# A change to a kernel

A Trainium2 kernel in raw Bass. Each change is traced through the code before it is run; then its result is given, and at the end why.

## The inputs

From the reference program:

~~~python
D_MODEL = 1024
BATCH = 1
SEQ = 256
DEPTH = 2
MEM_LEN = 256
EPS = 1e-6
Q_BLOCK = 128
A_HEADS = 8
A_QK_DIM = 64
A_V_DIM = 2 * A_QK_DIM
A_WIDTH = A_HEADS * A_V_DIM
B_WIDTH = D_MODEL // 2
CONV_W = 3
C_HEADS = 12
C_DIM = 128
C_WIDTH = C_HEADS * C_DIM
X_HEADS = 4
X_DIM = 128
X_WIDTH = X_HEADS * X_DIM
EVEN_MIX = A_WIDTH + B_WIDTH + X_WIDTH
ODD_MIX = C_WIDTH + X_WIDTH
EVEN_IN = 4 * A_WIDTH + 4 * B_WIDTH + 2 * X_WIDTH
ODD_IN = 4 * C_WIDTH + C_HEADS + 2 * X_WIDTH
DEPTH_2 = 1
GRID_W = 64
CTX_LEN = 256
HEAD_DIM = 64
ATTN_HEADS = 8
ATTN_KV_HEADS = 2
GQA_GROUP = ATTN_HEADS // ATTN_KV_HEADS
RET_HEADS = 8
ATTN_WIDTH = ATTN_HEADS * HEAD_DIM
KV_WIDTH = ATTN_KV_HEADS * HEAD_DIM
RET_WIDTH = RET_HEADS * HEAD_DIM
MIX_WIDTH = ATTN_WIDTH + RET_WIDTH
IN_PROJ_WIDTH = ATTN_WIDTH + 2 * KV_WIDTH + 4 * RET_WIDTH
FFN_HIDDEN = -(-8 * D_MODEL // (3 * 256)) * 256
N_MOD = 6
QBLOCK = 128
RET_CHUNK = 128
ROPE_BASE = 10000.0
ATTN_SCALE = HEAD_DIM ** -0.5
def setup_inputs(seed=0):
    out = dict(first_inputs(seed))
    for name, value in second_inputs(seed + 1).items():
        if name != "x":
            out[name + "_2"] = value
    return out
def setup_inputs(seed=0):
    import zlib
    import numpy as np
    out = dict(_drawn_inputs(seed))
    spreads = {}
    factors = {'e_norm_g': 3.112,
     'e_a_q_norm_g': 8.0,
     'e_a_k_norm_g': 8.0,
     'e_a_out_norm_g': 7.789,
     'e_b_conv_b': 8.0,
     'e_x_q_norm_g': 8.0,
     'e_x_k_norm_g': 8.0,
     'e_mem_norm_g': 8.0,
     'o_norm_g': 8.0,
     'o_c_q_norm_g': 8.0,
     'o_c_k_norm_g': 8.0,
     'o_x_q_norm_g': 8.0,
     'o_x_k_norm_g': 8.0,
     'o_mem_norm_g': 8.0,
     'g_post_mix_2': 200.0,
     'g_pre_ffn_2': 86.31,
     'g_post_ffn_2': 190.879,
     'q_norm_g_2': 64.0,
     'k_norm_g_2': 64.0,
     'ctx_2': 3.382,
     'c_ctx_2': 3.86,
     'b_mod_2': 8.0,
     'g_pre_mix_2': 8.0,
     'ret_decay_fwd_2': 8.0,
     'ret_decay_bwd_2': 8.0}
    for name, (base, spread) in spreads.items():
        noise = np.random.default_rng([zlib.crc32(name.encode()), seed]).standard_normal(out[name].shape)
        drawn = base * np.exp(spread * noise) if base else spread * noise
        out[name] = __import__('jax').numpy.asarray(drawn.astype(out[name].dtype))
    for name, factor in factors.items():
        out[name] = (out[name] * factor).astype(out[name].dtype)
    return out
~~~

## The kernel

This version passes the check below. Parts that the changes do not touch are left out, as marked.

~~~python
import math
from contextlib import ExitStack
import numpy as np
import concourse.bass as bass
from concourse import mybir
F32 = mybir.dt.float32
F32R = mybir.dt.float32r
ACT = mybir.ActivationFunctionType
ALU = mybir.AluOpType
AX = mybir.AxisListType
P = 128
D = 1024
T = 256
NT = T // P
KT = D // P
CW = 512
SUBK = 2
RAWK = 2
RAW_SLOTS, SPLIT_SLOTS, LEAD = 6, 4, 3
EPS = 1e-6
LAM_INIT = 0.8 - 0.6 * math.exp(-0.3 * 0)
FFN = 2816
EVEN_Y, ODD_Y, MIX_Y = 2048, 2048, 1024
# ... lines 24 to 37 left out
    pos = np.arange(T).reshape(NT, P).T.astype(np.float32)
    parts["expo"] = np.concatenate([pos + 1, T - pos, T - 1 - pos, pos], axis=1)
    at, out = 0, []
# ... lines 41 to 44 left out
    first = np.concatenate(out, axis=1)
# ... lines 46 to 48 left out
    tok = np.arange(T)
# ... lines 50 to 55 left out
    return first, ret, np.ascontiguousarray(np.concatenate([cc, ss], axis=1))
class Step:
    def __init__(self, kind, panel=None, sub=None, h=None, src=None, dst=None, waits=(), xn=None, ready=None,
                 key=None, scale=None, bias=None, half=None, tile=None, gs=None, c=None, h_evac=None, gate=None,
                 gate_tile=None, tiles=None, prev_s=None, part=None, what=None, after=0, rows=0, chunk=None,
                 u=None, ctx=None, prev=None, mod_read=None, bias_done=None, which=None, mod_sb=None,
                 v_evac=None, g=None, rope_done=None, qfb=None, prev_o=None, qkT_sb=None, m_ready=None,
                 am_ready=None, ret_sb=None, gate_ready=None, first=None, sq_ready=None, both=False, summed=None, q=0):
        self.kind, self.on, self.free = kind, {}, {}
        self.panel, self.sub, self.h, self.src, self.dst, self.waits = panel, sub, h, src, dst, waits
        self.xn, self.ready, self.key, self.scale, self.bias, self.half = xn, ready, key, scale, bias, half
        self.tile, self.gs, self.c, self.h_evac, self.gate = tile, gs, c, h_evac, gate
        self.gate_tile, self.tiles, self.prev_s, self.part = gate_tile, tiles, prev_s, part
        self.what, self.after, self.rows, self.chunk, self.u, self.ctx = what, after, rows, chunk, u, ctx
        self.prev, self.mod_read, self.bias_done, self.which, self.mod_sb = prev, mod_read, bias_done, which, mod_sb
        self.v_evac, self.g, self.rope_done, self.qfb, self.prev_o = v_evac, g, rope_done, qfb, prev_o
        self.qkT_sb, self.m_ready, self.am_ready, self.ret_sb = qkT_sb, m_ready, am_ready, ret_sb
        self.gate_ready, self.first, self.sq_ready = gate_ready, first, sq_ready
        self.both, self.summed, self.q = both, summed, q
class Panel:
    def __init__(self, w, col, ncols, src, orient, kts):
        self.w, self.col, self.ncols, self.src, self.orient, self.kts = w, col, ncols, src, orient, kts
class Sub:
# ... lines 79 to 84 stand in the diff
class Head:
    def __init__(self, type, g, j, tile, ready, gain=None, rows=None, part=0, base=0, kT_sb=None):
        self.type, self.g, self.j, self.tile, self.ready = type, g, j, tile, ready
        self.gain, self.rows, self.part, self.base, self.kT_sb = gain, rows, part, base, kT_sb
# ... lines 89 to 91 left out
class Plan:
    def __init__(self):
        self.steps = []
        self.count = {}
        self.subs = []
        self.busy = {}
        self.acc_uses = 0
        self.src = {}
        self.tile_ready = {}
        self.later = {}
        self.pos = 0
# ... lines 103 to 105 left out
        self.chunks = []
        self.pending = {}
        self.put_off = []
    def tick(self, st, *names):
        for n in names:
            self.count[n] = self.count.get(n, 0) + 1
            st.on[n] = self.count[n]
        if "ms_ready" in names and st.kind != "pv":
            st.ms_before, self.stat_ms = self.stat_ms, st.on["ms_ready"]
    def step(self, kind, **kw):
        st = Step(kind, **kw)
        self.steps.append(st)
        return st
    def uses(self, st, bank, by):
        st.free[bank] = self.busy.get(bank)
        self.busy[bank] = (by, st.on[by])
    def next_acc(self, st, by):
        st.acc = self.acc_uses % 2
# ... lines 124 to 126 left out
    def panel(self, w, col, ncols, src, evac, orient="tok", kts=KT, opened=False, order=None, put_off=False, heads_first=False, **kw):
        pan = Panel(w, col, ncols, src, orient, kts)
        pan.heads_first = heads_first
        ev = Step("evac_" + evac, panel=pan, **kw)
        ticks = {"norm": ("sq_ready", "ms_ready", "rstd_ready", "qk_evac"), "copy": ("v_evac",),
                 "gate": ("tanh_ready", "gate_ready"), "conv_h": ("v_evac",), "conv_c": ("conv_u",),
                 "conv_b": ("v_evac",), "conv_z": ("tanh_ready", "gate_ready"),
                 "resid": ("resid_done", "resid_done", "sq_ready", "sq_ready"), "forget": ("forget_sb",),
# ... lines 135 to 145 stand in the diff
        self.acc_uses += 1
        pan.done = 0
        pan.put_off = put_off
        if not opened:
            for a, b in order or [(0, kts)]:
                self.parts(pan, a, b)
        return ev
    def parts(self, pan, first, end):
        for k0 in range(first, end, SUBK):
            nk = min(SUBK, end - k0)
            first = pan.done == 0
            pan.done += nk
            waits = []
# ... lines 159 to 168 stand in the diff
                self.run_due(self.pos)
            if sub.last:
# ... lines 171 to 177 stand in the diff
                if scr_by:
                    self.uses(ev, "scr", scr_by)
                if pan.put_off:
# ... lines 181 to 187 stand in the diff
                        self.gated[k] = ev.on["gate_ready"]
                if ev.dst:
# ... lines 190 to 192 left out
                        self.tile_ready[k] = ev.on["y_ready"]
            self.run_due(self.pos)
            self.pos += 1
    def at(self, pos, make, rank=0):
        self.later.setdefault(max(pos, self.pos), []).append((rank, len(self.steps), make))
# ... lines 198 to 203 left out
    def norm_rows(self, src, dst, *waits, both=False, summed=None):
        st = self.step("rows_norm", src=src, dst=dst, waits=waits, both=both, summed=summed)
        if summed is None:
            self.tick(st, "sq_ready")
        self.tick(st, "ms_ready", "rstd_ready", "rows_ready")
        if both:
            self.tick(st, "rows_ready", "rows_act", "rows_act")
        if summed is None:
            self.uses(st, "scr", "sq_ready")
        return st
    def transposed(self, norm, key, scale, bias=None, pos=None, banks=("s0", "s1", "tp", "o")):
        def quarter(q):
            ready = [(n, norm.on[n] - 1 + q // 2 if norm.both else norm.on[n])
                     for n in ("rows_ready", "rows_act") if n in norm.on]
            st = self.step("rows_T", xn=norm.dst, ready=ready, key=key, scale=scale, bias=bias, q=q)
            self.tick(st, "rt_ps", "rt_hi", "rt_lo")
            if bias is not None:
                self.uses(st, "scr", "rt_lo")
# ... lines 222 to 228 stand in the diff
        for q in range(4):
            if pos is None:
                quarter(q)
            else:
                self.at(pos[q], lambda q=q: quarter(q), 1)
        def after(make):
# ... lines 235 to 240 stand in the diff
        self.pending[h.g] = self.pending.get(h.g, 0) + 1
        kind = h.type
# ... lines 243 to 246 left out
        def f2(transposes_due=0):
# ... lines 248 to 254 left out
            banks = ("s0", "s1") if kind == "A" else (f"s{h.n % 2}",)
# ... lines 256 to 258 left out
        def f3(part=0):
# ... lines 260 to 277 left out
                self.tile_ready[h.tile] = h.f4.on["y_ready"]
# ... lines 279 to 284 left out
            self.tile_ready[h.tile] = h.f5.on["y_ready"]
        def due(at, make, rank=0):
# ... lines 287 to 326 left out
                self.tile_ready[x.j] = st.on["y_ready"]
# ... lines 328 to 355 left out
    def residual(self):
        return [(n, self.count[n]) for n in ("resid_done", "post_done") if n in self.count]
    def load(self, what, after=0, rows=0):
        st = self.step("load", what=what, after=after, rows=rows)
        self.tick(st, "loaded_" + what)
        return st
    def mod(self, pos, chunk, ctx=False, gap=2):
        pos = max(pos, self.pos)
# ... lines 364 to 369 left out
        done = []
# ... lines 371 to 376 left out
        last = pos + (KT - 1) * stride
# ... lines 378 to 382 left out
        pos = max(pos, self.pos)
# ... lines 384 to 394 left out
def make_plan(stop=None):
    pl = Plan()
    def heads(kind, g, evs, base, n, tile0, gap=4, **kw):
        ready = [(s, e.on[s]) for e in evs for s in ("qk_evac", "v_evac") if s in e.on]
# ... lines 399 to 403 left out
    st = pl.norm_rows("g0", "g0", ("loaded_x0", 16), ("loaded_x1", 16), both=True)
# ... lines 405 to 407 left out
    W = "e_w_in"
# ... lines 409 to 437 left out
    ev = pl.panel(W, 5632, CW, "x", "conv_z", "col", tile=8)
    st = pl.step("conv", gate=ev.on["gate_ready"])
    pl.tick(st, "ytmp_ready", "yhi_ready", "y_ready")
    for k in range(8, 12):
        pl.tile_ready[k] = st.on["y_ready"]
    outs = [pl.panel("e_w_out", c * CW, CW, "y", "resid", kts=EVEN_Y // P, c=c, order=[(0, 8), (12, 16), (8, 12)])
            for c in range(2)]
# ... lines 445 to 449 left out
    st = pl.norm_rows("h", "gates", both=True, summed=outs)
# ... lines 451 to 453 left out
    pl.tile_ready = {}
    W = "o_w_in"
    pl.panel(W, 6144, 12, "x", "forget", "row")
    def forget_turn():
        st = pl.step("forget_turn")
# ... lines 459 to 463 left out
        st = pl.step("forget_sum")
# ... lines 465 to 474 left out
        st = pl.norm_rows("g2", "g2", ("loaded_ctx", 16))
# ... lines 476 to 503 left out
    V = "w_in_2"
# ... lines 505 to 510 stand in the diff
    if stop == 2:
# ... lines 512 to 514 left out
    pl.load("ret", after=pl.count["o_ps"])
    st = pl.norm_rows("h", "gates", both=True, summed=[o.panel.ev for o in outs])
# ... lines 517 to 523 stand in the diff
    q = pl.panel(V, 0, CW, "x", "normrope")
    pl.panel(V, 1792, CW, "side", "copy", dst=("g2", 1))
    v_evac = pl.count["v_evac"]
    def ctx_state():
        st = pl.step("ctx_state", v_evac=v_evac)
# ... lines 529 to 542 left out
        st = pl.step("gqa_kT", ready=[("rope_done", lat.on["rope_done"])])
# ... lines 544 to 550 left out
          pl.panel(V, 1280, CW, "x", "rope", dst=("g1", 1), put_off=True),
          pl.panel(V, 1792, CW, "x", "copy", dst=("g1", 2))]
# ... lines 553 to 559 stand in the diff
    pl.flush()
    for o in outs:
        pl.parts(o.panel, 4, 6)
    ret_out()
    for o in outs:
# ... lines 565 to 579 stand in the diff
        n = min(CW, FFN - j)
        slot = (j // CW) % 2
        a = pl.panel("w_ffn_in", j, n, "x", "ffa", "col", tile=4 * slot)
        pl.panel("w_ffn_in", FFN + j, n, "x", "ffb", "col", gate_tile=4 * slot, gate=a.on["gate_ready"],
# ... lines 584 to 592 stand in the diff
    ready = [("rope_done", rq[1].on["rope_done"]), ("v_evac", rq[2].on["v_evac"])]
    turned, queries, scores, out = {}, {}, {}, {}
    def ret_q():
        st = pl.step("ret_q", rope_done=pl.count["rope_done"])
# ... lines 597 to 617 left out
        st = pl.step("ret_norm", half=half, ret_sb=pl.count["ret_sb"])
# ... lines 619 to 621 left out
        st = pl.step("ret_out", half=half, gate_ready=pl.gated[4])
# ... lines 623 to 627 left out
            pl.tile_ready[k] = st.on["y_ready"]
# ... lines 629 to 639 left out
    for st in steps:
# ... lines 641 to 644 left out
        for n, kind, x in held:
# ... lines 646 to 658 left out
        elif st.kind in ("evac_normrope", "conv") or (st.kind == "evac_rope" and not st.panel.put_off) \
# ... lines 660 to 662 left out
def finish(pl):
    out = []
    n = len(pl.subs)
    made = 0
    def split():
        nonlocal made
        if made < n:
            out.append(Step("split", sub=pl.subs[made]))
# ... lines 671 to 678 stand in the diff
            split()
    out = late_halves(out)
    raws = []
    for st in out:
        if st.kind == "split":
            sub = st.sub
            if sub.k0 % RAWK == 0:
                nk = min(RAWK, sub.panel.kts - sub.k0)
# ... lines 687 to 697 left out
    pl.steps, pl.raws = out, raws
# ... lines 699 to 703 left out
qkT_ps qkT_sb s_ps s_rd mx_ready exp_ready p_ready PT_ps PT_sb o_ps on_ready oT_ps
# ... lines 705 to 711 stand in the diff
    pl = make_plan(stop)
    ctx = ExitStack()
    with ctx:
# ... lines 715 to 722 left out
        whi = sb("whi", [P, SPLIT_SLOTS, SUBK, CW], F32R)
        wlo = sb("wlo", [P, SPLIT_SLOTS, SUBK, CW], F32R)
        xhi, xlo = (sb(n, [P, KT, T], F32R) for n in ("xhi", "xlo"))
        side_at = place[0]
        shi = sb("shi", [P, KT, T], F32R)
        slo_at = place[0]
        slo = sb("slo", [P, KT, T], F32R)
# ... lines 730 to 737 left out
        gates = sb("gates", [P, 16, T])
        h_res = sb("h_res", [P, NT, D])
        pbuf = sb("pbuf", [P, 768])
        ptb = sb("ptb", [P, 512])
        qkT = sb("qkT", [P, 2, T])
        ytmp = sb("ytmp", [P, T])
        scr = sb("scr", [P, 1024])
# ... lines 745 to 765 left out
        mixsq = sb("mixsq", [P, 2, NT])
# ... lines 767 to 781 left out
        ident = const("ident")
        ones = const("tri", P, 2 * P)
        gflat = gates[:, :, :].rearrange("p k t -> p (k t)")
        rows_of = {"g0": g0[:, 0:2048].rearrange("p (t d) -> p t d", t=NT), "h": h_res[:, :, :],
                   "g2": g2[:, 0:2048].rearrange("p (t d) -> p t d", t=NT),
                   "gates": gflat[:, 0:2048].rearrange("p (t d) -> p t d", t=NT)}
# ... lines 788 to 802 left out
        mixed = g0[:, 0:2048].rearrange("p (t d) -> p t d", t=NT)
        post_gain = (g0[:, 2048:3072], g1[:, 0:1024])
        acc = ctx.enter_context(nc.psum_tensor("acc", [P, 4, CW], F32))
        spsum = ctx.enter_context(nc.psum_tensor("spsum", [P, 2, CW], F32))
        tp = ctx.enter_context(nc.psum_tensor("tp", [P, CW], F32))
        opsum = ctx.enter_context(nc.psum_tensor("opsum", [P, CW], F32))
        S = {n: ctx.enter_context(nc.semaphore(n)) for n in SEMS}
        def acc2(a, n=CW):
            return acc[:, 2 * a:2 * a + 2, 0:n]
        def acct(a, n=4):
            return acc[:, 2 * a:2 * a + 2, :].rearrange("p b (c t) -> p (b c) t", t=T)[:, 0:n, :]
        def bank_of(name):
            b = {"s0": spsum[:, 0, :], "s1": spsum[:, 1, :], "tp": tp[:, :], "o": opsum[:, :]}[name]
            return b.rearrange("p (k t) -> p k t", t=T)
        def operand(src, k):
            if src == "x":
                return xhi[:, k, :], xlo[:, k, :]
            if src == "side":
                return shi[:, k, :], slo[:, k, :]
            return (yhi[:, k, :], ylo[:, k, :]) if k < 16 else (zhi[:, k - 16, :], zlo[:, k - 16, :])
# ... lines 823 to 825 left out
        def scale_cols(key):
            if isinstance(key, int):
                return cols[:, key:key + 8]
            return {"mix_A": mcol["mix_A"][:, :], "ctx_A": mcol["ctx_A"][:, :], "ffn_A": mcol["ffn_A"][:, :],
                    "mix_B": modc[:, 0, 0:8], "ctx_B": modc[:, 1, 0:8], "ffn_B": modc[:, 0, 24:32]}[key]
# ... lines 831 to 836 left out
        def _(sp):
            for t in range(NT):
                sp.dma_start(rows_of["g0"][:, t, :], w["x"][0, t * P:(t + 1) * P, :]).then_inc(S[f"loaded_x{t}"], 16)
            for r in pl.raws:
# ... lines 841 to 843 left out
                src = w[r.w][r.row:r.row + r.nk * P, r.col:r.col + r.ncols].rearrange("(k p) n -> p k n", p=P)
# ... lines 845 to 847 left out
            for t in range(NT):
                sp.wait_ge(S[name], pl.count[name] - (t == 0 and name == "post_done"))
                sp.dma_start(out[0, t * P:(t + 1) * P, :], h_res[:, t, :]).then_inc(S["stored"], 16)
# ... lines 851 to 854 left out
        def _(pe):
            mm, tr = nc.tensor.matmul, nc.tensor.transpose
# ... lines 857 to 879 stand in the diff
                        o, a, z = acc[0:pan.ncols, 2 * pan.acc, 0:T], s.first and k == 0, s.last and k == s.nk - 1
                        wh, wl = (x[:, slot, k, 0:pan.ncols] for x in (whi, wlo))
# ... lines 882 to 897 stand in the diff
                tr(tp[:, 0:P], rows1, ident)
                mm(tp[:, P:P + 9], rows2, ident[0:9, 0:9], is_transpose=True).then_inc(S["cols_ps"], 1)
            def rows_T(st):
                wait(st.free[st.bank])
                for pair in st.ready:
                    wait(pair)
                bank = bank_of(st.bank)
                for k in range(2):
                    for t in range(NT):
                        kk = 2 * st.q + k
# ... lines 908 to 913 stand in the diff
                for pair in h.ready:
                    wait(pair)
# ... lines 916 to 921 left out
            def scores(st):
# ... lines 923 to 1097 left out
            def ret_out(st):
                pe.wait_ge(S["rn_ready"], st.on["rn_ready"])
                wait(st.free["tp"])
                for k in range(2):
                    for t in range(NT):
# ... lines 1103 to 1109 stand in the diff
                    "ret_out": ret_out}
            for st in pl.steps:
# ... lines 1112 to 1114 left out
        def _(act):
# ... lines 1116 to 1124 left out
            def wait(pair):
                if pair and pair[1] > 0:
                    act.wait_ge(S[pair[0]], pair[1])
            def link(ins):
                chain[0] += 1
                ins.then_inc(S["act_chain"], 1)
                act.wait_ge(S["act_chain"], chain[0])
            def raises(ins, st, name):
                ins.then_inc(S[name], 1)
            def stat(st, i):
                return pv_stat[:, i, :] if st.kind == "pv" else small[:, 3 * (st.on["rstd_ready"] % 3) + i, :]
# ... lines 1136 to 1144 left out
            def split(st):
                s = st.sub
                raw_wait(act, s.raw)
                if s.i >= SPLIT_SLOTS:
                    act.wait_ge(S["sub_done"], s.i - SPLIT_SLOTS + 1)
                n = s.panel.ncols
                nc.scalar.copy(whi[:, s.i % SPLIT_SLOTS, 0:s.nk, 0:n],
                               raw[:, s.raw.i % RAW_SLOTS, s.koff:s.koff + s.nk, 0:n]).then_inc(S["hi_ready"], 1)
# ... lines 1153 to 1168 left out
            def rows_T(st):
# ... lines 1170 to 1172 left out
                if st.bias is None:
# ... lines 1174 to 1176 left out
                    last.then_inc(S["rt_hi"], 1)
                    return
                wait(("mcol_done", st.ready_cols))
                b = scale_cols(st.bias)
                tmp = scr[:, st.q % 2 * CW:st.q % 2 * CW + CW].rearrange("p (k t) -> p k t", t=T)
                for dst in (hi, tmp):
                    if dst is tmp:
                        wait(st.free["scr"] if st.q == 0 else ("rt_lo", st.on["rt_lo"] - 2))
                    for k in range(2):
                        kk = 2 * st.q + k
# ... lines 1187 to 1192 stand in the diff
                    wait(("resid_done", st.on["resid_done"] - 1 + t))
                    if t == 1:
                        wait(("sq_ready", st.on["sq_ready"] - 1))
                    f(scr[:, 0:CW], h_res[:, t, st.c * CW:(st.c + 1) * CW], ACT.Square,
                      accum_out=mixsq[:, st.c, t:t + 1]).then_inc(S["sq_ready"], 1)
            def evac_norm(st):
                act.wait_ge(S["sub_done"], st.done)
                before_squares(st)
                f(scr[:, :].rearrange("p (t n) -> p t n", t=NT), acc2(st.acc), ACT.Square).then_inc(S["sq_ready"], 1)
# ... lines 1202 to 1346 left out
            def evac_mix(st):
                act.wait_ge(S["sub_done"], st.done)
                wait(st.free["scr"])
                f(scr[:, 0:CW], acc2(st.acc)[:, 0, :], ACT.Square, accum_out=mixsq[:, st.c, 0:1])\
                    .then_inc(S["sq_ready"], 1)
                wait(("v_evac", st.on["v_evac"] - 1))
                wait(("sq_ready", st.on["sq_ready"] - 1))
                f(scr[:, 0:CW], acc2(st.acc)[:, 1, :], ACT.Square, accum_out=mixsq[:, st.c, 1:2])\
                    .then_inc(S["sq_ready"], 1)
            def evac_ffb(st):
                wait(("ytmp_ready", st.on["ytmp_ready"]))
# ... lines 1358 to 1364 stand in the diff
                    "late_exp": late_exp, "g_q": g_q, "g_exps": g_exps, "g_PT": g_PT, "g_pv": g_pv, "PT": PT, "pv": pv, "oT": oT, "decays": decays, "ctx_state": ctx_state,
# ... lines 1366 to 1372 left out
        def _(dve):
            tt, ts, stt = nc.vector.tensor_tensor, nc.vector.tensor_scalar, nc.vector.scalar_tensor_tensor
            chain = [0]
            def wait(pair):
                if pair and pair[1] > 0:
                    dve.wait_ge(S[pair[0]], pair[1])
            def link(ins):
                chain[0] += 1
                ins.then_inc(S["dve_chain"], 1)
                dve.wait_ge(S["dve_chain"], chain[0])
            def stat(st, i):
                return pv_stat[:, i, :] if st.kind == "pv" else small[:, 3 * (st.on["rstd_ready"] % 3) + i, :]
            def mean(st, n, size):
                ts(stat(st, 1)[:, 0:n], stat(st, 0)[:, 0:n], 1.0 / size, EPS, ALU.mult, ALU.add)\
                    .then_inc(S["ms_ready"], 1)
# ... lines 1388 to 1414 left out
            def split(st):
                s, n = st.sub, st.sub.panel.ncols
                dve.wait_ge(S["hi_ready"], s.i + 1)
                slot = s.i % SPLIT_SLOTS
                tt(wlo[:, slot, 0:s.nk, 0:n], raw[:, s.raw.i % RAW_SLOTS, s.koff:s.koff + s.nk, 0:n],
                   whi[:, slot, 0:s.nk, 0:n].bitcast(F32), ALU.subtract).then_inc(S["lo_ready"], 1)
            def panels_rstd(st, done):
                wait(("sq_ready", done[0].on["sq_ready"]))
                link(ts(stat(st, 0)[:, 0:NT], mixsq[:, 0, :], 1.0 / D, EPS, ALU.mult, ALU.add))
                wait(("sq_ready", done[1].on["sq_ready"]))
                stt(stat(st, 1)[:, 0:NT], mixsq[:, 1, :], 1.0 / D, stat(st, 0)[:, 0:NT], ALU.mult, ALU.add)\
                    .then_inc(S["ms_ready"], 1)
                wait(("rstd_ready", st.on["rstd_ready"]))
# ... lines 1428 to 1788 left out
            def ret_out(st):
# ... lines 1790 to 1793 left out
                stt(z, tp[:, :].rearrange("p (k t) -> p k t", t=T), 0.5, gates[:, k:k + 2, :], ALU.mult, ALU.mult)\
                    .then_inc(S["ytmp_ready"], 1)
                wait(("yhi_ready", st.on["yhi_ready"]))
                tt(ylo[:, k:k + 2, :], z, yhi[:, k:k + 2, :].bitcast(F32), ALU.subtract).then_inc(S["y_ready"], 1)
            def evac_mix(st):
                dve.wait_ge(S["sub_done"], st.done)
                wait(("gate_sb", st.mod_sb))
                c = slice(st.c * CW, (st.c + 1) * CW)
# ... lines 1802 to 1813 stand in the diff
                n = len(st.tiles)
                z = scr[:, 0:n * T].rearrange("p (k t) -> p k t", t=T)
                wait(("gate_ready", st.gate))
                stt(z, gates[:, st.gate_tile:st.gate_tile + n, :], 0.5, acct(st.acc, n), ALU.mult, ALU.mult)\
                    .then_inc(S["ytmp_ready"], 1)
                wait(("yhi_ready", st.on["yhi_ready"]))
                tt(y_part(st.tiles[0], n, 1), z, y_part(st.tiles[0], n, 0).bitcast(F32), ALU.subtract)\
                    .then_inc(S["y_ready"], 1)
            does_late = {"evac_norm": evac_norm_late, "rows_norm": rows_norm_late, "conv": conv_late, "evac_rope": evac_rope_late,
                         "evac_normrope": evac_normrope_late, "scores": scores_late, "pv": pv_late}
            does = {"setup": setup, "setup_gains": setup_gains, "split": split, "rows_norm": rows_norm,
# ... lines 1825 to 1828 left out
                    "rope_tables": rope_tables, "evac_ctxkv": evac_kv, "evac_latkv": evac_kv,
# ... lines 1830 to 1836 stand in the diff
        @block.gpsimd
        def _(pool):
            def wait(pair):
# ... lines 1840 to 1846 stand in the diff
                ms, to = (pv_stat[:, i, :] for i in (1, 2)) if st.kind == "pv" else (small[:, i + k, 0:n] for k in (1, 2))
                wait(("ms_ready", st.on["ms_ready"]))
                nc.gpsimd.tensor_tensor(to, ms, half_neg[:, 0:n], ALU.pow).then_inc(S["rstd_ready"], 1)
# ... lines 1850 to 1934 left out
~~~

## The check

Each version is built for the chip and then run in the instruction-level simulator with its race detector on. The run must end, and the outputs must be finite and agree with the reference within bounds. A version can fail by a data race, a semaphore race, a deadlock, NaN or inf, wrong values, a read of memory that it has not written, or a refusal by the build. The simulator fills memory that was never written with NaN and refuses most reads of bytes that still belong to an earlier tile.

## Change 1, to the kernel above

~~~diff
--- before.py
+++ after.py
@@ -79,6 +79,7 @@
     def __init__(self, i, panel, k0, nk, first, last, waits):
         self.i, self.panel, self.k0, self.nk, self.waits = i, panel, k0, nk, waits
         self.first, self.last = first, last
+        self.pair, self.by_k = None, None
 class Load:
     def __init__(self, i, w, row, nk, col, ncols, read):
         self.i, self.w, self.row, self.nk, self.col, self.ncols, self.read = i, w, row, nk, col, ncols, read
@@ -135,11 +136,11 @@
                  "rope": ("rope_done",), "normrope": ("sq_ready", "ms_ready", "rstd_ready", "norm_mid", "rope_done"),
                  "ctxkv": ("sq_ready", "ms_ready", "rstd_ready", "norm_mid", "v_evac", "rope_done"),
                  "latkv": ("sq_ready", "ms_ready", "rstd_ready", "norm_mid", "v_evac", "rope_done"),
-                 "mix": ("sq_ready", "sq_ready", "v_evac", "v_evac"), "ffa": ("tanh_ready", "gate_ready"), "ffb": ("ytmp_ready", "yhi_ready", "y_ready")}
+                 "mix": ("sq_ready", "sq_ready", "v_evac", "v_evac"), "end": (), "ffa": ("tanh_ready", "gate_ready"), "ffb": ("ytmp_ready", "yhi_ready", "y_ready")}
         frees = {"norm": "qk_evac", "copy": "v_evac", "gate": "gate_ready", "conv_h": "v_evac", "conv_c": "conv_u",
                  "conv_b": "v_evac", "conv_z": "gate_ready", "resid": "resid_done", "forget": "forget_sb",
                  "rope": "rope_done", "normrope": "norm_mid", "ctxkv": "v_evac", "latkv": "v_evac",
-                 "mix": "v_evac", "ffa": "gate_ready", "ffb": "ytmp_ready"}
+                 "mix": "v_evac", "end": None, "ffa": "gate_ready", "ffb": "ytmp_ready"}
         pan.ev, pan.ticks, pan.frees = ev, ticks[evac], frees[evac]
         pan.acc = self.acc_uses % 2
         pan.free_acc = self.busy.get(("acc", pan.acc))
@@ -159,10 +160,14 @@
             if first:
                 waits += [pan.free_acc] if pan.free_acc else []
             if pan.src in self.src:
-                waits.append(("rt_lo", self.src[pan.src] - 3 + k0 // 2))
+                turned, per = self.src[pan.src]
+                waits.append(("rt_lo", turned - per + (k0 + nk) * per // KT))
             if pan.src == "y":
                 waits.append(("y_ready", max(self.tile_ready[k] for k in range(k0, k0 + nk))))
             sub = Sub(len(self.subs), pan, k0, nk, first, pan.done == pan.kts, waits)
+            if pan.src in self.src and per == KT and pan.orient == "col":
+                waits.pop()
+                sub.by_k = [("rt_lo", turned - per + k0 + k + 1) for k in range(nk)]
             self.subs.append(sub)
             self.steps.append(Step("sub", sub=sub))
             if sub.last and pan.heads_first:
@@ -171,7 +176,8 @@
                 ev = pan.ev
                 ev.done, ev.acc = len(self.subs), pan.acc
                 self.tick(ev, *pan.ticks)
-                self.busy[("acc", pan.acc)] = (pan.frees, ev.on[pan.frees])
+                if pan.frees:
+                    self.busy[("acc", pan.acc)] = (pan.frees, ev.on[pan.frees])
                 scr_by = {"evac_norm": "ms_ready", "evac_rope": "rope_done", "evac_normrope": "rope_done",
                           "evac_ctxkv": "rope_done", "evac_latkv": "rope_done", "evac_ffb": "y_ready",
                           "evac_mix": "sq_ready", "evac_resid": "sq_ready"}.get(ev.kind)
@@ -181,7 +187,7 @@
                     self.put_off.append(ev)
                     if ev.kind == "evac_rope":
                         self.put_off.append(Step("late_half", first=ev))
-                else:
+                elif ev.kind != "evac_end":
                     self.steps.append(ev)
                 if ev.kind in ("evac_gate", "evac_conv_z"):
                     for k in range(ev.tile, ev.tile + pan.ncols // P):
@@ -222,7 +228,7 @@
                 st.ready_cols = self.count["mcol_done"]
             st.bank = banks[q]
             self.uses(st, st.bank, "rt_lo")
-            self.src[key] = st.on["rt_lo"]
+            self.src[key] = st.on["rt_lo"], 4
             if then and q == 3:
                 then()
         then = None
@@ -235,6 +241,47 @@
             nonlocal then
             then = make
         return after
+    def transposed_by_k(self, xn, ready, key, scale, bias, pull=()):
+        banks = ("s0", "s1", "tp", "o")
+        st = self.step("rows_T0", xn=xn, ready=ready[0])
+        for b in banks:
+            st.free[b] = self.busy.get(b)
+        for k in range(KT):
+            st = self.step("rows_Tk", xn=xn, ready=ready[1], key=key, scale=scale, bias=bias, q=k)
+            self.tick(st, "rt_ps", "rt_hi", "rt_lo")
+            st.bank, st.ready_cols = banks[k % 4], self.count["mcol_done"]
+            self.uses(st, "scr", "rt_lo")
+            self.busy[st.bank] = ("rt_hi", st.on["rt_hi"])
+            self.src[key] = st.on["rt_lo"], KT
+            if k in pull:
+                self.step("pull")
+    def pair_last(self):
+        a, b = self.subs[-2:]
+        a.pair, b.pair = "first", a
+        for x in (a, b):
+            if x.last:
+                self.tick(x.panel.ev, "t0_done")
+    def mix_rows(self, ends, t, which, mod_sb):
+        st = self.step("mix_rows", part=t, summed=ends, which=which, mod_sb=mod_sb)
+        for x in ends:
+            self.tick(st, "sq_ready", "v_evac")
+            self.busy[("acc", x.acc)] = ("v_evac", st.on["v_evac"])
+        self.tick(st, "ms_ready", "rstd_ready")
+        self.uses(st, "scr", "sq_ready")
+        return st
+    def mix_add(self, rows):
+        st = self.step("mix_add", part=rows.part, first=rows)
+        self.tick(st, "post_done")
+        return st
+    def row_stat(self, add):
+        st = self.step("row_stat", part=add.part, first=add)
+        self.tick(st, "sq_ready", "ms_ready", "rstd_ready")
+        self.uses(st, "scr", "sq_ready")
+        return st
+    def row_scale(self, stat):
+        st = self.step("row_scale", part=stat.part, first=stat)
+        self.tick(st, "rows_ready", "rows_act")
+        return st
     def head(self, h, pos, gap=4):
         h.n = self.heads
         self.heads += 1
@@ -505,6 +552,10 @@
     pl.panel(V, 512, 256, "side", "ctxkv")
     outs = [pl.panel("o_w_out", c * CW, CW, "y", "resid", kts=ODD_Y // P, c=c, opened=True) for c in range(2)]
     pl.at(pl.pos + 9, lambda: pl.step("rope_tables"))
+    def ffn_cols():
+        assert set(range(4, 10)) <= set(pl.chunks)
+        pl.tick(pl.step("mod_cols", which="ffn", mod_sb=pl.count["mod_sb"]), "mcol_done")
+    pl.at(pl.pos + 11, ffn_cols)
     for c, a, e in ((0, 12, 16), (0, 0, 8), (1, 12, 16), (0, 8, 12), (1, 0, 12)):
         pl.parts(outs[c].panel, a, e)
     assert not any(pl.pending.values())
@@ -517,7 +568,8 @@
     pl.step("decays")
     pl.panel(V, 1280, CW, "side", "copy", dst=("g2", 0))
     k_evac = pl.count["v_evac"]
-    pl.transposed(st, "x", "mix_A", "mix_B")
+    pl.transposed_by_k("gates", [[(n, st.on[n] - 1), (n, st.on[n])] for n in ("rows_ready", "rows_act")],
+                       "x", "mix_A", "mix_B")
     for q in range(4):
         pl.at(pl.pos + q, lambda q=q: pl.step("kfb", q=q, v_evac=k_evac), 1)
     pl.tile_ready = {}
@@ -553,7 +605,7 @@
     assert not pl.put_off
     ret_out = retention(pl, rq, pl.pos)
     pl.panel(V, 2304, CW, "x", "gate", "col", tile=4)
-    outs = [pl.panel("w_out_2", c * CW, CW, "y", "mix", kts=MIX_Y // P, c=c, which=0, mod_sb=pl.count["gate_sb"],
+    outs = [pl.panel("w_out_2", c * CW, CW, "y", "end", kts=MIX_Y // P, c=c, which=0, mod_sb=pl.count["gate_sb"],
                      opened=True) for c in range(2)]
     for o in outs:
         pl.parts(o.panel, 0, 4)
@@ -565,15 +617,23 @@
         pl.parts(o.panel, 6, 8)
     assert set(pl.chunks) == set(range(10))
     pl.tile_ready = {}
-    st = pl.step("post", summed=outs, v_evac=pl.count["v_evac"])
-    pl.tick(st, "ms_ready", "rstd_ready", "post_done", "post_done")
+    pl.pair_last()
+    rows, add, stat, scaled = {}, {}, {}, {}
+    rows[0] = pl.mix_rows(outs, 0, 0, pl.count["gate_sb"])
+    add[0] = pl.mix_add(rows[0])
+    rows[1] = pl.mix_rows(outs, 1, 0, pl.count["gate_sb"])
     if stop == 3:
+        pl.mix_add(rows[1])
         pl.step("store")
         return finish(pl)
+    stat[0] = pl.row_stat(add[0])
+    add[1] = pl.mix_add(rows[1])
+    scaled[0] = pl.row_scale(stat[0])
+    stat[1] = pl.row_stat(add[1])
+    scaled[1] = pl.row_scale(stat[1])
+    pl.transposed_by_k("gates", [[(n, scaled[t].on[n]) for n in ("rows_ready", "rows_act")] for t in range(NT)],
+                       "x", "ffn_A", "ffn_B", pull=(3, 5))
     pl.load("post_ffn", after=pl.count["o_ps"])
-    st = pl.norm_rows("h", "gates", *pl.residual(), both=True)
-    pl.tick(pl.step("mod_cols", which="ffn", mod_sb=pl.count["mod_sb"]), "mcol_done")
-    pl.transposed(st, "x", "ffn_A", "ffn_B")
     m = pl.mod(pl.mod(pl.pos + 8, 10), 11)
     pl.gate_row(pl.gate_row(m + 4, 10), 11)
     for j in range(0, FFN, CW):
@@ -584,9 +644,10 @@
                  tiles=list(range(j // P, (j + n) // P)))
     outs = []
     for c in range(2):
-        outs.append(pl.panel("w_ffn_out", c * CW, CW, "y", "mix", kts=FFN // P, c=c, which=1, mod_sb=4))
-    st = pl.step("post", summed=outs, v_evac=pl.count["v_evac"])
-    pl.tick(st, "ms_ready", "rstd_ready", "post_done", "post_done")
+        outs.append(pl.panel("w_ffn_out", c * CW, CW, "y", ("mix", "end")[c], kts=FFN // P, c=c, which=1, mod_sb=4))
+    pl.pair_last()
+    for t in range(NT):
+        pl.mix_add(pl.mix_rows(outs[1:], t, 1, 4))
     pl.step("store")
     return finish(pl)
 def retention(pl, rq, pos):
@@ -671,8 +732,11 @@
             made += 1
     for st in pl.steps:
         if st.kind == "sub":
-            while made <= st.sub.i + LEAD and made < n:
+            while made <= st.sub.i + LEAD - (st.sub.pair not in (None, "first")) and made < n:
                 split()
+        if st.kind == "pull":
+            split()
+            continue
         out.append(st)
         if st.kind == "setup_gains" and made == 0 or (st.kind == "rows_norm" and made == 0):
             split()
@@ -705,7 +769,7 @@
 forget_sb forget_ps logf_ready logf_e cum_ps cum_sb cum_sb2 cum_out rows_in mask0 mask1
 gq_ps gq_sb gs_ps g_max g_exp g_p gPT_ps gPT_sb go_ps
 kfb_ready state_ps state_sb kT_ps kT_sb qfb_ready m_arg m_exp m_ready am_ready ret_sb ret_mid rn_ready
-post_done mcol_done cols_ps cols_sb gains_ready lam_in lam_exp tanh_c lg_exp dec_arg dec_exp setup_pool gate_diag gate_ps gate_sb logf_a
+post_done t0_done mcol_done cols_ps cols_sb gains_ready lam_in lam_exp tanh_c lg_exp dec_arg dec_exp setup_pool gate_diag gate_ps gate_sb logf_a
 taps_done dve_chain act_chain pool_chain stored""".split()
 def program(nc, w, out, stop=None):
     first_c, ret_c, rope_c = constants()
@@ -857,23 +921,46 @@
             def wait(pair):
                 if pair:
                     pe.wait_ge(S[pair[0]], pair[1])
+            def tok_tile(s, t):
+                pan, slot = s.panel, s.i % SPLIT_SLOTS
+                o = acc[:, 2 * pan.acc + t, 0:pan.ncols]
+                for k in range(s.nk):
+                    hi, lo = operand(pan.src, s.k0 + k)
+                    a, z = s.first and k == 0, s.last and k == s.nk - 1
+                    hi, lo = hi[:, t * P:(t + 1) * P], lo[:, t * P:(t + 1) * P]
+                    mm(o, hi, whi[:, slot, k, 0:pan.ncols], start=a, stop=False)
+                    mm(o, hi, wlo[:, slot, k, 0:pan.ncols], start=False, stop=False)
+                    last = mm(o, lo, whi[:, slot, k, 0:pan.ncols], start=False, stop=z)
+                return last
+            def col_tile(s, c, k):
+                pan, slot = s.panel, s.i % SPLIT_SLOTS
+                o = acct(pan.acc)[:, c, :]
+                hi, lo = operand(pan.src, s.k0 + k)
+                a, z = s.first and k == 0 and c % 2 == 0, s.last and k == s.nk - 1
+                wh, wl = (t[:, slot, k, c * P:(c + 1) * P] for t in (whi, wlo))
+                mm(o, wh, hi, start=a, stop=False, skip_group_check=True)
+                mm(o, wl, hi, start=False, stop=False, skip_group_check=True)
+                return mm(o, wh, lo, start=False, stop=z, skip_group_check=True)
             def sub(st):
                 s, pan = st.sub, st.sub.panel
                 for pair in s.waits:
                     wait(pair)
                 pe.wait_ge(S["lo_ready"], s.i + 1)
                 slot = s.i % SPLIT_SLOTS
-                last = None
-                if pan.orient == "tok":
+                if s.pair == "first":
+                    last = tok_tile(s, 0)
+                    if s.last:
+                        last.then_inc(S["t0_done"], 1)
+                    return
+                if s.pair:
+                    last = tok_tile(s, 0)
+                    if s.last:
+                        last.then_inc(S["t0_done"], 1)
+                    tok_tile(s.pair, 1).then_inc(S["sub_done"], 1)
+                    last = tok_tile(s, 1)
+                elif pan.orient == "tok":
                     for t in range(NT):
-                        o = acc[:, 2 * pan.acc + t, 0:pan.ncols]
-                        for k in range(s.nk):
-                            hi, lo = operand(pan.src, s.k0 + k)
-                            a, z = s.first and k == 0, s.last and k == s.nk - 1
-                            hi, lo = hi[:, t * P:(t + 1) * P], lo[:, t * P:(t + 1) * P]
-                            mm(o, hi, whi[:, slot, k, 0:pan.ncols], start=a, stop=False)
-                            mm(o, hi, wlo[:, slot, k, 0:pan.ncols], start=False, stop=False)
-                            last = mm(o, lo, whi[:, slot, k, 0:pan.ncols], start=False, stop=z)
+                        last = tok_tile(s, t)
                 elif pan.orient == "row":
                     for k in range(s.nk):
                         hi, lo = operand(pan.src, s.k0 + k)
@@ -882,16 +969,15 @@
                         mm(o, wh, hi, start=a, stop=False)
                         mm(o, wl, hi, start=False, stop=False)
                         last = mm(o, wh, lo, start=False, stop=z)
+                elif s.by_k:
+                    for k in range(s.nk):
+                        wait(s.by_k[k])
+                        for c in range(pan.ncols // P):
+                            last = col_tile(s, c, k)
                 else:
                     for c in range(pan.ncols // P):
-                        o = acct(pan.acc)[:, c, :]
                         for k in range(s.nk):
-                            hi, lo = operand(pan.src, s.k0 + k)
-                            a, z = s.first and k == 0 and c % 2 == 0, s.last and k == s.nk - 1
-                            wh, wl = (t[:, slot, k, c * P:(c + 1) * P] for t in (whi, wlo))
-                            mm(o, wh, hi, start=a, stop=False, skip_group_check=True)
-                            mm(o, wl, hi, start=False, stop=False, skip_group_check=True)
-                            last = mm(o, wh, lo, start=False, stop=z, skip_group_check=True)
+                            last = col_tile(s, c, k)
                 last.then_inc(S["sub_done"], 1)
             def setup(st):
                 pe.wait_ge(S["loaded_rows"], 16 * 3)
@@ -908,6 +994,17 @@
                         last = tr(bank[:, k, t * P:(t + 1) * P],
                                   rows_of[st.xn][:, t, kk * P:(kk + 1) * P], ident)
                 last.then_inc(S["rt_ps"], 1)
+            def rows_T0(st):
+                for b in ("s0", "s1", "tp", "o"):
+                    wait(st.free[b])
+                for k in range(KT):
+                    if k % 4 == 0:
+                        wait(st.ready[k // 4])
+                    tr(bank_of(("s0", "s1", "tp", "o")[k % 4])[:, k // 4, 0:P], rows_of[st.xn][:, 0, k * P:(k + 1) * P], ident)
+            def rows_Tk(st):
+                k = st.q
+                wait(st.ready[k // 4])
+                tr(bank_of(st.bank)[:, k // 4, P:T], rows_of[st.xn][:, 1, k * P:(k + 1) * P], ident).then_inc(S["rt_ps"], 1)
             def qkT_(st):
                 h = st.h
                 wait(st.free["tp"])
@@ -1103,7 +1200,7 @@
                         kk = 2 * st.half + k
                         last = tr(tp[:, k * T + t * P:k * T + (t + 1) * P], ret[:, t, kk * P:(kk + 1) * P], ident)
                 last.then_inc(S["rt_ps"], 1)
-            does = {"sub": sub, "setup": setup, "rows_T": rows_T, "qkT": qkT_, "scores": scores, "PT": PT, "pv": pv,
+            does = {"sub": sub, "setup": setup, "rows_T": rows_T, "rows_T0": rows_T0, "rows_Tk": rows_Tk, "qkT": qkT_, "scores": scores, "PT": PT, "pv": pv,
                     "oT": oT, "mod_out": mod_out, "gate_rows": gate_rows, "forget_turn": forget_turn, "forget_sum": forget_sum, "ctx_state": ctx_state,
                     "gqa_kT": gqa_kT, "g_q": g_q, "g_scores": g_scores, "g_PT": g_PT, "g_pv": g_pv,
                     "ret_T": ret_T, "ret_T2": ret_T2, "ret_scores": ret_scores, "ret_pv": ret_pv,
@@ -1187,6 +1284,37 @@
                         last = f(dst[:, k, :], bank_of(st.bank)[:, k, :], ACT.Identity, scale=a[:, kk:kk + 1],
                                  bias=b[:, kk:kk + 1])
                 last.then_inc(S["rt_hi"], 1)
+            def rows_Tk(st):
+                k = st.q
+                hi = (xhi if st.key == "x" else shi)[:, k, :]
+                a, b = scale_cols(st.scale)[:, k:k + 1], scale_cols(st.bias)[:, k:k + 1]
+                x = bank_of(st.bank)[:, k // 4, :]
+                wait(("rt_ps", st.on["rt_ps"]))
+                wait(("mcol_done", st.ready_cols))
+                f(hi, x, ACT.Identity, scale=a, bias=b)
+                if k == 0:
+                    wait(st.free["scr"])
+                elif k >= 4:
+                    wait(("rt_lo", st.on["rt_lo"] - 4))
+                f(scr[:, k % 4 * T:k % 4 * T + T], x, ACT.Identity, scale=a, bias=b).then_inc(S["rt_hi"], 1)
+            def mix_rows(st):
+                for i, x in enumerate(st.summed):
+                    if st.part == 0:
+                        wait(("t0_done", x.on["t0_done"]))
+                        wait(st.free["scr"])
+                    else:
+                        act.wait_ge(S["sub_done"], x.done)
+                        wait(("sq_ready", st.on["sq_ready"] - len(st.summed)))
+                    f(scr[:, x.c * CW:(x.c + 1) * CW], acc2(x.acc)[:, st.part, :], ACT.Square,
+                      accum_out=mixsq[:, x.c, st.part:st.part + 1]).then_inc(S["sq_ready"], 1)
+            def row_stat(st):
+                wait(("post_done", st.first.on["post_done"]))
+                wait(st.free["scr"])
+                f(scr[:, :], h_res[:, st.part, :], ACT.Square, accum_out=stat(st, 0)[:, 0:1]).then_inc(S["sq_ready"], 1)
+            def row_scale(st):
+                wait(("rstd_ready", st.first.on["rstd_ready"]))
+                f(rows_of["gates"][:, st.part, CW:D], h_res[:, st.part, CW:D], ACT.Copy, scale=stat(st.first, 2)[:, 0:1])\
+                    .then_inc(S["rows_act"], 1)
             def evac_resid(st):
                 wait(st.free["scr"])
                 for t in range(NT):
@@ -1358,7 +1486,8 @@
                 n = len(st.tiles)
                 nc.scalar.copy(y_part(st.tiles[0], n, 0), scr[:, 0:n * T].rearrange("p (k t) -> p k t", t=T))\
                     .then_inc(S["yhi_ready"], 1)
-            does = {"setup_gains": setup_gains, "split": split, "rows_norm": rows_norm, "rows_T": rows_T,
+            does = {"setup_gains": setup_gains, "split": split, "rows_norm": rows_norm, "rows_T": rows_T, "rows_Tk": rows_Tk,
+                    "mix_rows": mix_rows, "row_stat": row_stat, "row_scale": row_scale,
                     "evac_norm": evac_norm, "evac_normrope": evac_norm, "evac_copy": evac_copy, "evac_gate": evac_gate,
                     "evac_conv_z": evac_gate, "evac_ffa": evac_gate, "evac_conv_h": evac_conv_h,
                     "evac_conv_b": evac_conv_b, "conv": conv, "forget_log": forget_log, "forget_sum": forget_sum, "qkT": qkT_,
@@ -1802,12 +1931,36 @@
                 tt(mixed[:, 1, c], acc2(st.acc)[:, 1, :], post_gain[st.which][:, c], ALU.mult).then_inc(S["v_evac"], 1)
                 wait(("sq_ready", st.on["sq_ready"] - 1))
                 tt(mixed[:, 0, c], acc2(st.acc)[:, 0, :], post_gain[st.which][:, c], ALU.mult).then_inc(S["v_evac"], 1)
-            def post(st):
-                panels_rstd(st, [x.panel.ev for x in st.summed])
-                wait(("v_evac", st.v_evac))
-                for t in range(NT):
-                    stt(h_res[:, t, :], mixed[:, t, :], stat(st, 2)[:, t:t + 1], h_res[:, t, :],
-                        ALU.mult, ALU.add).then_inc(S["post_done"], 1)
+            def mix_rows(st):
+                t, n = st.part, len(st.summed)
+                wait(("gate_sb", st.mod_sb))
+                for i, x in enumerate(st.summed):
+                    wait(("sq_ready", st.on["sq_ready"] - (n - 1 - i)))
+                    if x.c == 0 or n == 1:
+                        link(ts(stat(st, 0)[:, 0:1], mixsq[:, 0, t:t + 1], 1.0 / D, EPS, ALU.mult, ALU.add))
+                    if x.c == 1:
+                        stt(stat(st, 1)[:, 0:1], mixsq[:, 1, t:t + 1], 1.0 / D, stat(st, 0)[:, 0:1], ALU.mult, ALU.add)\
+                            .then_inc(S["ms_ready"], 1)
+                    c = slice(x.c * CW, (x.c + 1) * CW)
+                    tt(mixed[:, t, c], acc2(x.acc)[:, t, :], post_gain[st.which][:, c], ALU.mult).then_inc(S["v_evac"], 1)
+            def mix_add(st):
+                t, x = st.part, st.first
+                wait(("rstd_ready", x.on["rstd_ready"]))
+                wait(("v_evac", x.on["v_evac"]))
+                stt(h_res[:, t, :], mixed[:, t, :], stat(x, 2)[:, 0:1], h_res[:, t, :], ALU.mult, ALU.add)\
+                    .then_inc(S["post_done"], 1)
+            def row_stat(st):
+                wait(("sq_ready", st.on["sq_ready"]))
+                mean(st, 1, D)
+            def row_scale(st):
+                wait(("rstd_ready", st.first.on["rstd_ready"]))
+                ts(rows_of["gates"][:, st.part, 0:CW], h_res[:, st.part, 0:CW], stat(st.first, 2)[:, 0:1], None, ALU.mult)\
+                    .then_inc(S["rows_ready"], 1)
+            def rows_Tk(st):
+                hi, lo = ((xhi, xlo) if st.key == "x" else (shi, slo))
+                wait(("rt_hi", st.on["rt_hi"]))
+                tt(lo[:, st.q, :], scr[:, st.q % 4 * T:st.q % 4 * T + T], hi[:, st.q, :].bitcast(F32), ALU.subtract)\
+                    .then_inc(S["rt_lo"], 1)
             def evac_ffb(st):
                 dve.wait_ge(S["sub_done"], st.done)
                 wait(st.free["scr"])
@@ -1830,7 +1983,8 @@
                     "evac_rope": evac_rope, "evac_normrope": evac_normrope, "decays": decays,
                     "g_scores": g_scores, "g_norm": g_norm, "g_pv": g_pv,
                     "kfb": kfb_, "ret_q": ret_q, "ret_arg": ret_arg, "ret_two": ret_two, "ret_scores": ret_scores,
-                    "ret_norm": ret_norm, "ret_out": ret_out, "evac_mix": evac_mix, "post": post, "evac_ffb": evac_ffb}
+                    "ret_norm": ret_norm, "ret_out": ret_out, "evac_mix": evac_mix, "evac_ffb": evac_ffb,
+                    "mix_rows": mix_rows, "mix_add": mix_add, "row_stat": row_stat, "row_scale": row_scale, "rows_Tk": rows_Tk}
             for st in pl.steps:
                 if st.kind in does:
                     does[st.kind](st)
@@ -1840,7 +1994,7 @@
                 if pair and pair[1] > 0:
                     pool.wait_ge(S[pair[0]], pair[1])
             groups_of = {"rows_norm": NT, "evac_norm": 16, "evac_normrope": 16, "evac_ctxkv": 4, "evac_latkv": 4,
-                         "pv": NT, "ret_norm": 8, "post": NT}
+                         "pv": NT, "ret_norm": 8, "mix_rows": 1, "row_stat": 1}
             def rstd(st):
                 n = 1024 // st.gs if st.kind == "evac_norm" else groups_of[st.kind]
                 i = 3 * (st.on["rstd_ready"] % 3)
~~~

### Trace

1. The diff, hunk by hunk.
- `Sub` gains `pair` and `by_k`.
- Panel type `end` has no ticks and no `frees`.
- The `rt_lo` wait uses `(turned, per)`, and col panels get per-k waits.
- `busy` is skipped for `end`, and its evac step is not appended.
- `transposed` stores 4.
- New plan functions: `transposed_by_k` (banks s0, s1, tp, o; `rt_ps`, `rt_hi`, `rt_lo`; scr), `pair_last` (`t0_done`), `mix_rows`, `mix_add`, `row_stat`, `row_scale`.
- `ffn_cols` moves earlier.
- `mix_A` and `ffn_A` transposes go by k, `post` is replaced, and the `post_ffn` load comes later.
- `finish` gets a shorter lead for a pair, and `pull`.
- PE gets `tok_tile`, `col_tile`, paired subs, `rows_T0`, `rows_Tk`. ACT, DVE and Pool get matching handlers.

2. Wait values. With `per` = 4, k0 = 0, nk = 2: turned - 4 + 2*4//8 = turned - 3, the old value; k0 = 6 gives turned. With `per` = 8, k0 = 0 gives turned - 6, two tiles done; k0 = 6 gives turned. For a col sub, `waits.pop()` removes the pair just appended, since src is not "y", and `by_k` gives turned - 7, turned - 6 for k0 = 0. These counts agree.

3. Can the pair lose a split slot? For subs a and b = a+1, PE runs a tile 0, b tile 0, a tile 1 (inc `sub_done`), b tile 1 (inc). Splits before b reach b+2. Split b+2 waits `sub_done` >= b+2-4+1 = b-1, which subs before a supply. The two pulls make b+3 and b+4, needing b and b+1, which are the pair's own increments and wait on nothing from those splits. No cycle. For `w_out_2` both subs are last, so `t0_done` rises twice; for FFN only b is last, at k 20-21, and a's tile 0 precedes it on PE.

4. `mix_rows` with two ends: part 0 ticks `sq_ready` to v+1, v+2; DVE waits on - 1, then on, so each bank is squared by ACT before DVE reads it. Part 1 uses the other bank of each acc after `sub_done`. With one end, c = 1, `mixsq[:, 0, t]` comes from the earlier `evac_mix`, below the `sq_ready` value waited on. The sum goes through `link`. That holds.

5. Statistic slots: rstd values r, r+1, r+2, r+3 use slots modulo 3, so `row_stat` 1 reuses the slot of `mix_rows` 0. ACT first waits `post_done` of `mix_add` 1, and DVE ran `mix_add` 0, the slot's reader, earlier in order. That closes it.

6. Scratch in `rows_Tk`: k = 0 waits `free["scr"]`; k = 4 reuses quarter 0 after `rt_lo` on - 4, the subtraction of k = 0; k = 7 waits for k = 3. DVE waits `rt_hi`, raised by the second ACT instruction of that k. Scratch is ordered.

7. Are the `mix_A` row waits enough? The old quarter waits both `rows_ready` and `rows_act` at on - 1 for q = 0, 1, and it reads both row tiles at kk 0..3, columns 0..511. Since the old code is sound, the first increments together cover columns 0..511 of both tiles; for kk 4..7 it waits both at on. New `rows_T0` reads tile 0: k = 0..3 after `rows_ready` >= on - 1 alone, k = 4..7 after `rows_act` >= on - 1 added. Columns 512..1023 of tile 0 were formerly read only after both final increments, and `rows_norm` is not changed by the diff. The body of `rows_norm` is left out, so which engine writes which piece cannot be fixed. The mismatch is a strong suspicion of an unordered read. The `ffn_A` call has its own counts: `row_scale` gives DVE columns 0..511 and ACT 512..1023 per tile, which matches `st.ready[k // 4]`.

8. Banks in the by-k transposes, using fully printed lines. `rows_T0` waits the old users of all four banks, then writes tile 0 of k = 0..7: k and k+4 share a bank, at `[:, 0, 0:P]` and `[:, 1, 0:P]`. Next PE writes `bank_of(st.bank)[:, k // 4, P:T]` for k = 0 in s0, k = 1 in s1, k = 2 in tp, k = 3 in o, and k = 4 in s0 again. Its only wait is `wait(st.ready[k // 4])`, which is about rows, not about ACT.

9. ACT for k = 0 waits `rt_ps` for that transpose and reads `x = bank_of(st.bank)[:, k // 4, :]` twice out of s0, then raises `rt_hi`. Does anything make PE's k = 4 write into s0 wait for that `rt_hi`? The plan records `self.busy[st.bank] = ("rt_hi", ...)`, but only `rows_T0` carries `free` for these banks, taken before the loop; `rows_Tk` on PE never reads it. The `pull` steps become splits, which PE does not run, and no sub lies between k = 3 and k = 4. For `ffn_A`, `rows_act` of tile 1 is raised on ACT before its k = 0 read, so it orders nothing here. The same holds for 5 against 1, 6 against 2 and 7 against 3.

10. The bytes differ: columns 0..255 are read and 384..511 written, one 2 KiB bank over the same partitions. The Trainium skill's PSUM page says a TensorE write and a ScalarE read of one bank and quadrant at once is a collision even at disjoint columns, and that guards go by bank. PE has three short transposes between `rt_ps` of k = 0 and its k = 4 write, while ACT has two 256-column activations plus a possible wait on `mcol_done`, so overlap is expected.

11. Other places. `xhi` overwrites follow `rt_ps`, which follows older PE reads in PE order. The `ffn_cols` assertion depends on left-out chunk positions. The `post_ffn` load's target is left out.

12. Weighing: counts, slots and statistics close. The unordered pair is the ACT read of k against the PE write of k+4 in one PSUM bank, first met in the `mix_A` transposes, where step 7 also leaves a row read weaker than the old waits. Both are races, and no wait stands that would turn either into a hang. The forecast is a race report.

Verdict before the run: it fails with a data race (chance of passing: 17 in 100).

### Result

The version failed with a data race.

~~~text
PsumBankConflict: PSUM bank conflict (core 0): Activation READ(spsum) and the earlier PE WRITE(spsum) both use PSUM bank 4, partitions 0-31, and nothing orders them: the earlier instruction is PE instruction #3096 and engine Activation is only synchronized with PE instructions through #3092.
Prior Instruction I-4711 :  PE Matmult wait:S[rows_act]>=6 out=[dt.float32@spsum_set+384:[[1024, 128], [1, 128]]] in=[dt.float32@cst_79_set:[[776, 128], [1, 128]], dt.float32@gates_65_set+1536:[[4096, 128], [1, 128]]] start_tensor_calc=True stop_tensor_calc=True is_transpose=True tile_size=(128, 128) tile_position=(0, 0)  update:S[rt_ps]++1
Current Instruction I-8455 : ACT Activation wait:S[mcol_done]>=2 out=[dt.float32r@xhi_52_set:[[2048, 128], [1, 256]]] in=[dt.float32@spsum_set:[[1024, 128], [1, 256]], dt.float32@modc_88_set:[[96, 128], [1, 1]], dt.float32@mc_mix_A_89_set:[[8, 128], [1, 1]], 0] func=ActivationFunctionType.Identity 
~~~

## Why change 1 failed

Another version passed the same check. Against the failing version:

~~~diff
--- before.py
+++ after.py
@@ -246,9 +246,15 @@
         st = self.step("rows_T0", xn=xn, ready=ready[0])
         for b in banks:
             st.free[b] = self.busy.get(b)
+        turned = []
+        for j, b in enumerate(banks):
+            turned.append(self.step("rows_T1", xn=xn, ready=ready[1], q=j))
+            self.tick(turned[j], "rt_ps")
+            turned[j].bank = b
         for k in range(KT):
-            st = self.step("rows_Tk", xn=xn, ready=ready[1], key=key, scale=scale, bias=bias, q=k)
-            self.tick(st, "rt_ps", "rt_hi", "rt_lo")
+            st = self.step("rows_Tk", key=key, scale=scale, bias=bias, q=k)
+            st.on["rt_ps"] = turned[k % 4].on["rt_ps"]
+            self.tick(st, "rt_hi", "rt_lo")
             st.bank, st.ready_cols = banks[k % 4], self.count["mcol_done"]
             self.uses(st, "scr", "rt_lo")
             self.busy[st.bank] = ("rt_hi", st.on["rt_hi"])
@@ -1001,10 +1007,12 @@
                     if k % 4 == 0:
                         wait(st.ready[k // 4])
                     tr(bank_of(("s0", "s1", "tp", "o")[k % 4])[:, k // 4, 0:P], rows_of[st.xn][:, 0, k * P:(k + 1) * P], ident)
-            def rows_Tk(st):
-                k = st.q
-                wait(st.ready[k // 4])
-                tr(bank_of(st.bank)[:, k // 4, P:T], rows_of[st.xn][:, 1, k * P:(k + 1) * P], ident).then_inc(S["rt_ps"], 1)
+            def rows_T1(st):
+                for i in range(2):
+                    k = st.q + 4 * i
+                    wait(st.ready[i])
+                    last = tr(bank_of(st.bank)[:, i, P:T], rows_of[st.xn][:, 1, k * P:(k + 1) * P], ident)
+                last.then_inc(S["rt_ps"], 1)
             def qkT_(st):
                 h = st.h
                 wait(st.free["tp"])
@@ -1200,7 +1208,7 @@
                         kk = 2 * st.half + k
                         last = tr(tp[:, k * T + t * P:k * T + (t + 1) * P], ret[:, t, kk * P:(kk + 1) * P], ident)
                 last.then_inc(S["rt_ps"], 1)
-            does = {"sub": sub, "setup": setup, "rows_T": rows_T, "rows_T0": rows_T0, "rows_Tk": rows_Tk, "qkT": qkT_, "scores": scores, "PT": PT, "pv": pv,
+            does = {"sub": sub, "setup": setup, "rows_T": rows_T, "rows_T0": rows_T0, "rows_T1": rows_T1, "qkT": qkT_, "scores": scores, "PT": PT, "pv": pv,
                     "oT": oT, "mod_out": mod_out, "gate_rows": gate_rows, "forget_turn": forget_turn, "forget_sum": forget_sum, "ctx_state": ctx_state,
                     "gqa_kT": gqa_kT, "g_q": g_q, "g_scores": g_scores, "g_PT": g_PT, "g_pv": g_pv,
                     "ret_T": ret_T, "ret_T2": ret_T2, "ret_scores": ret_scores, "ret_pv": ret_pv,
~~~

The reported pair is the fifth tile-1 transpose against ACT's first read. `spsum_set+384` is s0, k = 4: `tr(bank_of(st.bank)[:, k // 4, P:T], ...)` starts at column 256 + 128, and `gates_65_set+1536` is tile 1, column 512. ACT reads s0 columns 0..255 for k = 0.

`rows_Tk` raises `rt_ps` once per k, and ACT's `wait(("rt_ps", st.on["rt_ps"]))` for k = 0 covers PE only through #3092. The transposes of k = 1, 2, 3 follow, so k = 4 is #3096. PE waits only `wait(st.ready[k // 4])`, here `rows_act` >= 6. PE's `rows_Tk` never waits for the recorded `("rt_hi", ...)`, so the k = 4 write may meet the k = 0 read in one bank.

In the passing kernel `rows_T` fills its bank, raises `rt_ps` last, and waits `st.free[st.bank]` first. The repair restores this: `rows_T1` writes both k = j and j + 4, then increments, and `st.on["rt_ps"] = turned[k % 4].on["rt_ps"]` makes ACT wait for both. This cures the fault.

The rule is stated by the message and by the Trainium skill's PSUM page: order two engines by bank and quadrant, even at disjoint columns. That page says a collision raises an error and reads mostly return wrong data, so the result on a chip could be wrong too (not run there).

The trace in hindsight. Steps 8 to 10 decided it, naming the exact pair, k = 4 write against k = 0 read.

Step 7 is false at "k = 4..7 after `rows_act` >= on - 1 added". The comprehension builds one list per name, so `ready[0]` is `rows_ready` at on - 1 and on, and `ready[1]` is `rows_act` at on - 1 and on. `rows_T0` waits `rows_ready` >= on for k = 4..7, and the message's `rows_act>=6` at k = 4 fits. Step 12's "Both are races" is therefore false for the second. It rested partly on the left-out `rows_norm`; the passing version keeps those row waits and the race detector accepts them.

The result settles step 11's doubt on the `ffn_cols` assertion, since a program was built.

To carry over. When a transpose is split so that two pieces share a PSUM bank and the first piece signals its reader, check that the second piece's TensorE write is either covered by that signal or waits for the reader, counting by bank and not by column.
